# Start-up of the trunk: first two modulation slices, first norm's sum of squares, and ScalarE table order

A Trainium2 kernel in raw Bass, reviewed for correctness before it was run.

## The reference

~~~python
import math
import jax, jax.numpy as jnp
from jax import lax
import numpy as np
D_MODEL = 1024
BATCH = 1
SEQ = 512
DEPTH = 2
N_MIXERS = 2
D_FF = 2816
EPS = 1e-6
A_HEADS = 4
A_DK = 128
A_DV = 256
A_QK = A_HEADS * A_DK
A_V = A_HEADS * A_DV
A_CONV = 4
A_CHUNK = 64
A_PROJ = 2 * A_QK + 2 * A_V + 2 * A_HEADS
B_HEADS = 4
B_DH = 128
B_DV = 2 * B_DH
B_QK = B_HEADS * 2 * B_DH
B_V = B_HEADS * B_DV
B_PROJ = 2 * B_QK + B_V
ROPE_THETA = 500000.0
ROPE_DIM = B_DH // 4
Q_BLOCK = 128
N_A = (DEPTH + 1) // 2
N_B = DEPTH // 2
kernel_name = "hybrid_mlstm_diffattn_macaron_adaln"
def rmsnorm(x, g):
    x32 = x.astype(jnp.float32)
    y = x32 * lax.rsqrt(jnp.mean(x32 * x32, -1, keepdims=True) + EPS)
    return (y * g.astype(jnp.float32)).astype(x.dtype)
def modulate(x, g, shift, scale):
    return rmsnorm(x, g) * (1.0 + scale[:, None, :]) + shift[:, None, :]
def swiglu(h, w13, w2):
    gate, up = jnp.split(h @ w13, 2, axis=-1)
    return (jax.nn.silu(gate) * up) @ w2
def rope_partial(x, cos, sin):
    half = ROPE_DIM // 2
    c = cos[:, :, None, None, :]
    s = sin[:, :, None, None, :]
    x1 = x[..., :half]
    x2 = x[..., half:ROPE_DIM]
    return jnp.concatenate([x1 * c - x2 * s, x2 * c + x1 * s, x[..., ROPE_DIM:]], axis=-1)
def mlstm_cell(q, k, v, log_i, log_f):
    nb, H, S, dk = q.shape
    dv = v.shape[-1]
    L = A_CHUNK
    nc = S // L
    def to_chunks(t):
        return jnp.moveaxis(t.reshape(nb, H, nc, L, *t.shape[3:]), 2, 0)
    xs = tuple(to_chunks(t) for t in (q, k, v, log_i, log_f))
    causal = jnp.tril(jnp.ones((L, L), dtype=bool))
    def step(carry, inp):
        C, n, m = carry
        qc, kc, vc, ic, fc = inp
        b = jnp.cumsum(fc, axis=-1)
        a = b + m[..., None]
        dlog = jnp.where(causal, b[..., :, None] - b[..., None, :] + ic[..., None, :], -jnp.inf)
        m_t = jnp.maximum(a, dlog.max(-1))
        dw = jnp.exp(dlog - m_t[..., None])
        inter = jnp.exp(a - m_t)
        s = jnp.einsum('bhtd,bhsd->bhts', qc, kc) * dw
        num = inter[..., None] * jnp.einsum('bhtd,bhvd->bhtv', qc, C) + jnp.einsum('bhts,bhsv->bhtv', s, vc)
        den = inter * jnp.einsum('bhtd,bhd->bht', qc, n) + s.sum(-1)
        h = num / jnp.maximum(jnp.abs(den), jnp.exp(-m_t))[..., None]
        b_last = b[..., -1]
        wlog = b_last[..., None] - b + ic
        m_new = jnp.maximum(b_last + m, wlog.max(-1))
        decay = jnp.exp(b_last + m - m_new)
        w = jnp.exp(wlog - m_new[..., None])
        C_new = decay[..., None, None] * C + jnp.einsum('bhs,bhsv,bhsd->bhvd', w, vc, kc)
        n_new = decay[..., None] * n + jnp.einsum('bhs,bhsd->bhd', w, kc)
        return (C_new, n_new, m_new), h
    init = (jnp.zeros((nb, H, dv, dk), jnp.float32),
            jnp.zeros((nb, H, dk), jnp.float32),
            jnp.zeros((nb, H), jnp.float32))
    _, hs = lax.scan(step, init, xs)
    return jnp.moveaxis(hs, 0, 2).reshape(nb, H, S, dv)
def mlstm_mixer(h, w_in, conv_w, conv_b, b_if, norm_g, w_out):
    nb, S, _ = h.shape
    p = h @ w_in
    qk, v, o, gates = jnp.split(p, [2 * A_QK, 2 * A_QK + A_V, 2 * A_QK + 2 * A_V], axis=-1)
    qk = lax.conv_general_dilated(qk, conv_w[:, None, :], window_strides=(1,),
                                  padding=[(A_CONV - 1, 0)],
                                  dimension_numbers=('NWC', 'WIO', 'NWC'),
                                  feature_group_count=2 * A_QK) + conv_b
    qk = jax.nn.silu(qk)
    q, k = jnp.split(qk, 2, axis=-1)
    def heads(t, d):
        return t.reshape(nb, S, A_HEADS, d).transpose(0, 2, 1, 3).astype(jnp.float32)
    q = heads(q, A_DK)
    k = heads(k, A_DK) * (A_DK ** -0.5)
    v = heads(v, A_DV)
    gates = (gates + b_if).astype(jnp.float32).transpose(0, 2, 1)
    log_i = gates[:, :A_HEADS]
    log_f = jax.nn.log_sigmoid(gates[:, A_HEADS:])
    hh = mlstm_cell(q, k, v, log_i, log_f).transpose(0, 2, 1, 3)
    hh = hh * lax.rsqrt(jnp.mean(hh * hh, -1, keepdims=True) + EPS)
    hh = hh.reshape(nb, S, A_V) * norm_g.astype(jnp.float32)
    y = (jax.nn.sigmoid(o.astype(jnp.float32)) * hh).astype(h.dtype)
    return y @ w_out
def diff_attn_mixer(h, cos, sin, w_in, lam, norm_g, w_out, lam_init):
    nb, S, _ = h.shape
    p = h @ w_in
    q, k, v = jnp.split(p, [B_QK, 2 * B_QK], axis=-1)
    q = rope_partial(q.reshape(nb, S, B_HEADS, 2, B_DH).astype(jnp.float32), cos, sin) * (B_DH ** -0.5)
    k = rope_partial(k.reshape(nb, S, B_HEADS, 2, B_DH).astype(jnp.float32), cos, sin)
    v = v.reshape(nb, S, B_HEADS, B_DV).astype(jnp.float32).transpose(0, 2, 1, 3)
    lf = lam.astype(jnp.float32)
    lam_full = jnp.exp(jnp.sum(lf[0] * lf[1])) - jnp.exp(jnp.sum(lf[2] * lf[3])) + lam_init
    q = q.transpose(0, 2, 3, 1, 4)
    k = k.transpose(0, 2, 3, 1, 4)
    n_blk = S // Q_BLOCK
    qb = jnp.moveaxis(q.reshape(nb, B_HEADS, 2, n_blk, Q_BLOCK, B_DH), 3, 0)
    k_idx = jnp.arange(S)
    def block(args):
        qblk, bi = args
        q_idx = bi * Q_BLOCK + jnp.arange(Q_BLOCK)
        s = jnp.einsum('bhcqd,bhckd->bhcqk', qblk, k)
        s = jnp.where(k_idx[None, :] <= q_idx[:, None], s, -jnp.inf)
        pr = jax.nn.softmax(s, axis=-1)
        a = pr[:, :, 0] - lam_full * pr[:, :, 1]
        return jnp.einsum('bhqk,bhkd->bhqd', a, v)
    o = lax.map(block, (qb, jnp.arange(n_blk)))
    o = jnp.moveaxis(o, 0, 2).reshape(nb, B_HEADS, S, B_DV).transpose(0, 2, 1, 3)
    o = o * lax.rsqrt(jnp.mean(o * o, -1, keepdims=True) + EPS) * norm_g.astype(jnp.float32) * (1.0 - lam_init)
    return o.reshape(nb, S, B_V).astype(h.dtype) @ w_out
def setup_inputs(seed: int = 0) -> dict:
    key = jax.random.key(seed)
    ks = jax.random.split(key, 24)
    f32 = jnp.float32
    def nrm(k, shape, scale):
        return jax.random.normal(k, shape, f32) * scale
    x = nrm(ks[0], (BATCH, SEQ, D_MODEL), 1.0)
    c = nrm(ks[1], (BATCH, D_MODEL), 1.0)
    offs = jax.random.randint(ks[2], (BATCH, 1), 0, 1024, dtype=jnp.int32)
    positions = (offs + jnp.arange(SEQ, dtype=jnp.int32)[None, :]).astype(jnp.int32)
    ada_w = nrm(ks[3], (DEPTH, D_MODEL, 9 * D_MODEL), 0.3 * D_MODEL ** -0.5)
    ada_base = jnp.zeros((DEPTH, 3, 3, D_MODEL), f32).at[:, :, 2, :].set(1.0)
    ada_b = (ada_base + nrm(ks[4], (DEPTH, 3, 3, D_MODEL), 0.02)).reshape(DEPTH, 9 * D_MODEL)
    norm_g = 1.0 + nrm(ks[5], (DEPTH, 3, D_MODEL), 0.02)
    ffn_w13 = nrm(ks[6], (DEPTH, 2, D_MODEL, 2 * D_FF), D_MODEL ** -0.5)
    ffn_w2 = nrm(ks[7], (DEPTH, 2, D_FF, D_MODEL), D_FF ** -0.5)
    a_w_in = nrm(ks[8], (N_A, D_MODEL, A_PROJ), D_MODEL ** -0.5)
    a_conv_w = nrm(ks[9], (N_A, A_CONV, 2 * A_QK), A_CONV ** -0.5)
    a_conv_b = nrm(ks[10], (N_A, 2 * A_QK), 0.02)
    i_bias = nrm(ks[11], (N_A, A_HEADS), 0.1)
    f_bias = jnp.linspace(3.0, 6.0, A_HEADS, dtype=f32)[None, :] + nrm(ks[12], (N_A, A_HEADS), 0.1)
    a_b_if = jnp.concatenate([i_bias, f_bias], axis=-1)
    a_norm_g = 1.0 + nrm(ks[13], (N_A, A_V), 0.02)
    a_w_out = nrm(ks[14], (N_A, A_V, D_MODEL), A_V ** -0.5)
    b_w_in = nrm(ks[15], (N_B, D_MODEL, B_PROJ), D_MODEL ** -0.5)
    b_lam = nrm(ks[16], (N_B, 4, B_DH), 0.1)
    b_norm_g = 1.0 + nrm(ks[17], (N_B, B_DV), 0.02)
    b_w_out = nrm(ks[18], (N_B, B_V, D_MODEL), B_V ** -0.5)
    final_g = 1.0 + nrm(ks[19], (D_MODEL,), 0.02)
    return {"x": x, "c": c, "positions": positions, "ada_w": ada_w, "ada_b": ada_b,
            "norm_g": norm_g, "ffn_w13": ffn_w13, "ffn_w2": ffn_w2,
            "a_w_in": a_w_in, "a_conv_w": a_conv_w, "a_conv_b": a_conv_b, "a_b_if": a_b_if,
            "a_norm_g": a_norm_g, "a_w_out": a_w_out,
            "b_w_in": b_w_in, "b_lam": b_lam, "b_norm_g": b_norm_g, "b_w_out": b_w_out,
            "final_g": final_g}
def reference(x, c, positions, ada_w, ada_b, norm_g, ffn_w13, ffn_w2,
              a_w_in, a_conv_w, a_conv_b, a_b_if, a_norm_g, a_w_out,
              b_w_in, b_lam, b_norm_g, b_w_out, final_g):
    inv_freq = ROPE_THETA ** (-jnp.arange(0, ROPE_DIM, 2, dtype=jnp.float32) / ROPE_DIM)
    ang = positions.astype(jnp.float32)[..., None] * inv_freq
    cos, sin = jnp.cos(ang), jnp.sin(ang)
    cond = jax.nn.silu(c)
    for i in range(DEPTH):
        ada = (cond @ ada_w[i] + ada_b[i]).reshape(-1, 3, 3, D_MODEL)
        h = modulate(x, norm_g[i, 0], ada[:, 0, 0], ada[:, 0, 1])
        x = x + 0.5 * ada[:, 0, 2, None, :] * swiglu(h, ffn_w13[i, 0], ffn_w2[i, 0])
        h = modulate(x, norm_g[i, 1], ada[:, 1, 0], ada[:, 1, 1])
        j = i // N_MIXERS
        if i % N_MIXERS == 0:
            y = mlstm_mixer(h, a_w_in[j], a_conv_w[j], a_conv_b[j], a_b_if[j], a_norm_g[j], a_w_out[j])
        else:
            lam_init = 0.8 - 0.6 * math.exp(-0.3 * i)
            y = diff_attn_mixer(h, cos, sin, b_w_in[j], b_lam[j], b_norm_g[j], b_w_out[j], lam_init)
        x = x + ada[:, 1, 2, None, :] * y
        h = modulate(x, norm_g[i, 2], ada[:, 2, 0], ada[:, 2, 1])
        x = x + 0.5 * ada[:, 2, 2, None, :] * swiglu(h, ffn_w13[i, 1], ffn_w2[i, 1])
    return rmsnorm(x, final_g)
_drawn_inputs = setup_inputs
def setup_inputs(seed=0):
    import zlib
    import numpy as np
    out = dict(_drawn_inputs(seed))
    spreads = {}
    factors = {'a_conv_b': 8.0, 'a_norm_g': 12.773, 'b_norm_g': 23.937, 'final_g': 7.907}
    for name, (base, spread) in spreads.items():
        noise = np.random.default_rng([zlib.crc32(name.encode()), seed]).standard_normal(out[name].shape)
        drawn = base * np.exp(spread * noise) if base else spread * noise
        out[name] = __import__('jax').numpy.asarray(drawn.astype(out[name].dtype))
    for name, factor in factors.items():
        out[name] = (out[name] * factor).astype(out[name].dtype)
    return out
~~~

## The kernel before

This version passed the check below.

Parts that the change does not touch are left out, as marked.

~~~python
import math
from contextlib import ExitStack
import numpy as np
import concourse.bass as bass
from concourse import mybir
F32 = mybir.dt.float32
F32R = mybir.dt.float32r
I32 = mybir.dt.int32
ALU = mybir.AluOpType
ACT = mybir.ActivationFunctionType
AX = mybir.AxisListType
P = 128
D = 1024
S = 512
FF = 2816
KT = D // P
FT = FF // P
ST = S // P
HEADS = 4
DK = 128
DV = 256
TAPS = 4
EPS = 1e-6
LAYERS = 2
SUBS = 3 * LAYERS
ROPE_DIM = DK // 4
HALF = ROPE_DIM // 2
ROPE_THETA = 500000.0
LAM_INIT = 0.8 - 0.6 * math.exp(-0.3 * 1)
MASKED = -1e30
SLOTS = 4
RAWS = 2
# ... lines 33 to 36 left out
UNITS_FFN = N13 + NW2
UNITS_A = 8 + 1 + 8 + 8 + 8
UNITS_B = 16 + 8 + 8
U_F0 = 0
U_A = U_F0 + UNITS_FFN
U_F1 = U_A + UNITS_A
U_F2 = U_F1 + UNITS_FFN
U_B = U_F2 + UNITS_FFN
U_F3 = U_B + UNITS_B
U_END = U_F3 + UNITS_FFN
U_FFN = (U_F0, U_F1, U_F2, U_F3)
# ... lines 48 to 50 left out
T_A = more_uses(T_F0, *[N13 // 4] * 4)
T_A_OUT = more_uses(T_A, 10, 10, 10, 10)
T_F1 = more_uses(T_A_OUT, 2, 2, 3, 3)
T_F2 = more_uses(T_F1, *[N13 // 4] * 4)
T_B = more_uses(T_F2, *[N13 // 4] * 4)
T_B_OUT = more_uses(T_B, 10, 10, 18, 18)
T_F3 = more_uses(T_B_OUT, 2, 2, 3, 3)
T_FFN = (T_F0, T_F1, T_F2, T_F3)
O_FFN = ((0, 0), (10, 9), (15, 13), (29, 26))
O_A = (5, 4)
O_B = (20, 17)
O_A_OUT = more_uses(O_A, 4, 4)
O_B_OUT = more_uses(O_B, 8, 8)
N_FFN = (0, 2, 3, 5)
SQUARES = (KT + 1, KT + 4, KT + 1, KT + 1, KT + 4, KT + 1)
SQ_BASE = tuple(sum(SQUARES[:r]) for r in range(SUBS))
ADD_BASE = tuple(SQ_BASE[r] + r for r in range(SUBS))
Q_IN = (0, 16, 40, 56, 72, 96, 112)
HALVES = tuple(SQ_BASE[r] - KT * r for r in range(SUBS))
Q_A_OUT = 32
Q_B_OUT = 88
QK_TILE = tuple(8 * (r % 4 // 2) + 2 * (r // 4) + r % 2 for r in range(16))
H2 = S // 2
LATE_FFN = 5
LATE_MIXER = (0, 3, 5, 7)
SLICES = 9 * LAYERS
EARLY = 2
ADA_F0 = 8
ADA_F1 = SLICES - EARLY - ADA_F0
COLS = {}
# ... lines 81 to 85 left out
N_COLS = _n
TWO_PI = 2.0 * math.pi
# ... lines 88 to 95 left out
def build_trunk(nc, xT, cols, gate_bias, rope_rows, positions, ada, w13, w2, wa, wb, out):
    ctx = ExitStack()
    with ctx:
        def sem(name):
            return ctx.enter_context(nc.semaphore(name))
# ... lines 101 to 148 left out
        row_max = place("row_max", [P, 2, 2])
        row_sum = place("row_sum", [P, 2, 2])
        row_inv = place("row_inv", [P, 2, 2])
        bg_col = place("bg_col", [P, 2])
        assert top[0] <= nc.sbuf_usable_end, (top[0], nc.sbuf_usable_end)
        def carve(parts, start, end):
            made = []
            for name, shape in parts:
                made.append(at(name, shape, F32, start))
                start += int(np.prod(shape[1:])) * 4
            assert start <= end, (parts, start - end)
            return made
        early_ada, x_sq, early_acc = carve(
            [("early_ada", [P, EARLY * KT, 1024]), ("x_sq", [P, KT, S]), ("early_acc", [P, 1024])],
            region, region_end)
        a_qk, a_v, a_o, a_h, neg_m, exp_m = carve(
            [("a_qk", [P, 8, S]), ("a_v", [P, ST, 1024]), ("a_o", [P, 8, S]), ("a_h", [P, 8, S]),
             ("neg_m", [P, HEADS, S]), ("exp_m", [P, HEADS, S])], region, region_end)
        rows = at("rows", [HEADS, 8, S], F32, region + 3 * 16384)
        WT_OFF = (0, 512, 896, 1152)
        a_wt = carve([("a_wt0", [P, 1280]), ("a_wt1", [P, 1280])], ada_region, region)
        b_qk, b_v, b_o, b_at0, b_at1, b_cos, b_sin, b_rot, b_tmp = carve(
            [("b_qk", [P, 16, S]), ("b_v", [P, ST, 1024]), ("b_o", [P, 8, S]),
             ("b_at0", [P, ST, S]), ("b_at1", [P, ST, S]),
             ("b_cos", [ROPE_DIM, S]), ("b_sin", [ROPE_DIM, S]), ("b_rot", [ROPE_DIM, S]),
             ("b_tmp", [ROPE_DIM, S])], region, region_end)
# ... lines 175 to 177 left out
        acc = ctx.enter_context(nc.psum_tensor("acc", [P, 4, S], F32))
        outp = ctx.enter_context(nc.psum_tensor("outp", [P, 2, S], F32))
        stat = ctx.enter_context(nc.psum_tensor("stat", [P, S], F32))
        aux = ctx.enter_context(nc.psum_tensor("aux", [P, S], F32))
# ... lines 182 to 187 left out
        out_free = [sem(f"out_free{i}") for i in range(2)]
        sq_done = sem("sq_done")
        sq_added = sem("sq_added")
        stat_done = sem("stat_done")
        std_ready = sem("std_ready")
        rstd_ready = sem("rstd_ready")
        rstd_spread = sem("rstd_spread")
        scale_ready = sem("scale_ready")
        gate_ready = sem("gate_ready")
        src_ready = sem("src_ready")
        act_hi_ready = sem("act_hi_ready")
        act_lo_ready = sem("act_lo_ready")
        g_hi_ready = sem("g_hi_ready")
        g_lo_ready = sem("g_lo_ready")
        early_loaded = [sem(f"early_loaded{i}") for i in range(4)]
        ada_loaded = [sem(f"ada_loaded{i}") for i in range(2)]
        ada_used = sem("ada_used")
        early_used = sem("early_used")
        colsum_done = sem("colsum_done")
        ada_ready = sem("ada_ready")
        col_loaded = sem("col_loaded")
        small_loaded = sem("small_loaded")
        pos_loaded = sem("pos_loaded")
        x_loaded = sem("x_loaded")
        cond_ready = sem("cond_ready")
        pool_consts = sem("pool_consts")
        dve_consts = sem("dve_consts")
        lam_mul_ready = sem("lam_mul_ready")
        lam_sum_done = sem("lam_sum_done")
        lam_exp_ready = sem("lam_exp_ready")
        lam_ready = sem("lam_ready")
        a_qk_ready = sem("a_qk_ready")
# ... lines 220 to 269 left out
        def _(sp):
            def load_unit(u, src, n=1024, wait=None):
                base, more = u
                if wait is not False:
                    sp.wait_ge(lo_ready, base + more - RAWS + 1)
                sp.dma_start(raw[base % RAWS][:, 0:n], src).then_inc(raw_loaded[base % RAWS], 16)
            def load_ada(sl, first, more=0):
                for k in range(first, first + 4):
                    a = (sl - EARLY) * KT + k
                    if a >= 2:
                        sp.wait_ge(ada_used, a + more * KT - 1)
                    sp.dma_start(ada_raw[k % 2][:, :], ada[EARLY * KT + a + more * KT])\
                      .then_inc(ada_loaded[k % 2], 16)
            def ffn(p, ada_first, ada_steps):
                U = U_FFN[p]
                last = FT // 2 - 1
                def load13(n, more=0):
                    load_unit((U + n, 4 * more), w13[p * N13 + n + 4 * more],
                              wait=None if U + n >= RAWS else False)
                def load2(o, m, more=0):
                    n, k0 = W2_SPLIT[m] * P, W2_START[m] * P
# ... lines 291 to 299 left out
                if ada_steps:
                    step(0, 0, True)
                    with sp.Fori(0, min(ada_steps, last) - 1) as i:
                        step(1, i, True)
                done = min(ada_steps, last)
                if done < last:
                    with sp.Fori(0, last - done) as i:
                        step(done, i, False)
                for j in range(2):
                    load2(0, 2 * j)
                    load2(0, 2 * j + 1)
                    if ada_steps > last:
                        load_ada(ada_first + last, 4 * j)
                with sp.Fori(0, KT - 1) as o:
                    for m in range(4):
                        load2(1, m, o)
            for c in range(4):
                sp.dma_start(early_ada[:, 4 * c:4 * c + 4, :],
                             ada[4 * c:4 * c + 4].rearrange("u p n -> p u n")).then_inc(early_loaded[c], 16)
            ffn(0, EARLY, ADA_F0)
            with sp.Fori(0, (UNITS_A - 1) // 4) as i:
                for k in range(4):
                    load_unit((U_A + k, 4 * i), wa[4 * i + k])
            load_unit((U_A + UNITS_A - 1, 0), wa[UNITS_A - 1])
            ffn(1, EARLY + ADA_F0, ADA_F1)
            ffn(2, 0, 0)
            sp.wait_ge(ada_ready, SLICES)
            sp.dma_start(pos_i[:, :], positions.broadcast_to([ROPE_DIM, S])).then_inc(pos_loaded, 16)
            with sp.Fori(0, UNITS_B // 4) as i:
                for k in range(4):
                    load_unit((U_B + k, 4 * i), wb[4 * i + k])
            ffn(3, 0, 0)
            for half in range(2):
                for k in (0, 4):
                    sp.wait_ge(src_ready, Q_IN[SUBS] + 8 * half + k + 4)
                    sp.dma_start(out[k:k + 4, :, tok(half)].rearrange("k p s -> p k s"),
                                 x[:, k:k + 4, tok(half)]).then_inc(stored, 16)
            sp.wait_ge(stored, 16 * 4)
        @block.gpsimd
        def _(pool):
            pool.memset(ident[:, :], 0.0).then_inc(pool_step, 1)
            pool.memset(mask_st[:, :], 0.0).then_inc(pool_step, 1)
            pool.memset(mask_ts[:, :], 0.0).then_inc(pool_step, 1)
            pool.memset(select[:, :, :], 0.0).then_inc(pool_step, 1)
            pool.memset(ones[:, :], 1.0).then_inc(pool_consts, 1)
            pool.memset(eps[:, :], EPS).then_inc(pool_consts, 1)
            pool.wait_ge(pool_step, 4)
            pool.affine_select(out=ident[:, :], in_=ident[:, :], compare_op=ALU.not_equal, fill=1.0,
                               base=0, pattern=[[-1, P]], channel_multiplier=1).then_inc(pool_consts, 1)
# ... lines 349 to 355 left out
            def low_part(base, more, n=1024):
                pool.wait_ge(hi_ready, base + more + 1)
                s = base % SLOTS
                pool.tensor_tensor(w_lo[s][:, 0:n], raw[base % RAWS][:, 0:n],
                                   w_hi[s][:, 0:n].bitcast(F32), ALU.subtract).then_inc(lo_ready, 1)
            def group_loop(U, n):
                with pool.Fori(0, n) as i:
                    for k in range(4):
                        low_part(U + k, 4 * i)
            def ffn(p):
                group_loop(U_FFN[p], N13 // 4)
                with pool.Fori(0, KT) as o:
                    for m in range(4):
                        low_part(U_FFN[p] + N13 + m, 4 * o, W2_SPLIT[m] * P)
            ffn(0)
            group_loop(U_A, (UNITS_A - 1) // 4)
            low_part(U_A + UNITS_A - 1, 0)
            ffn(1)
            ffn(2)
            group_loop(U_B, UNITS_B // 4)
            ffn(3)
        @block.tensor
        def _(pe):
            def three(bank, a_hi, a_lo, b_hi, b_lo, start, stop):
                pe.matmul(bank, a_hi, b_hi, start=start, stop=False)
                pe.matmul(bank, a_hi, b_lo, start=False, stop=False)
                return pe.matmul(bank, a_lo, b_hi, start=False, stop=stop)
# ... lines 383 to 429 left out
                    s = u % SLOTS
                    pe.wait_ge(lo_ready, u + 1)
                    for tt in range(ST):
                        if m == 0:
                            take_acc(T, first + tt)
                        for k in (2 * m, 2 * m + 1):
                            last = v_product(acc[:, tt, :], tt, k, s)
                    last.then_inc(unit_done, 1)
            def v_product(bank, tt, k, s):
                t, n = slice(tt * P, tt * P + P), k % 2 * 512
                return three(bank, h_hi[:, k, t], h_lo[:, k, t], w_hi[s][:, n:n + 512],
                             w_lo[s][:, n:n + 512], k == 0, k == KT - 1)
            def colsum(sums, n):
                for t in range(KT):
                    last = pe.matmul(aux[:, t:t + 1], sums[:, t * P:(t + 1) * P], ones[:, 0:1],
                                     start=True, stop=True)
                last.then_inc(colsum_done, 1)
            def norm_sum(n, half):
                r = n - 1
                if r >= 0:
                    pe.wait_ge(sq_added, ADD_BASE[r] + 1 + (KT if half == 0 else SQUARES[r]))
                for j in (2 * half, 2 * half + 1):
                    t = slice(j * P, (j + 1) * P)
                    if r >= 0:
                        last = pe.matmul(stat[:, j:j + 1], sumsq[:, t], ones[:, 0:1], start=True, stop=True)
                        continue
                    for k in range(KT):
                        pe.wait_ge(sq_done, k + 1)
                        last = pe.matmul(stat[:, j:j + 1], x_sq[:, k, t], ones[:, 0:1],
                                         start=k == 0, stop=k == KT - 1)
                last.then_inc(stat_done, 1)
            def spread_rstd(n, half):
                pe.wait_ge(rstd_ready, 2 * n + half + 1)
                pe.matmul(rstd_bank(half), ones[:, :], rstd[:, tok(half)], start=True, stop=True)\
                  .then_inc(rstd_spread, 1)
            def ffn(p, ada_first, ada_steps):
                U, T, W = U_FFN[p], T_FFN[p], U_FFN[p] + N13
                first_group(U, T, N_FFN[p])
                def step(i, more, with_ada):
                    for k in range(4):
                        pe.wait_ge(acc_free[k], T[k] + i + more)
                        unit(U + 4 * i + k, 4 * more, acc[:, k, :])
                        if k == 2 and with_ada:
                            pe.wait_ge(ada_used, 8 * (ada_first - EARLY + i + more))
                            pe.wait_ge(ada_ready, ada_first + i - 1 + more)
                            colsum(ada_acc, 0)
                if ada_steps:
                    n = min(ada_steps, FT // 2 - 1)
                    with pe.Fori(0, n) as i:
                        step(1, i, True)
                    if n + 1 < FT // 2:
                        with pe.Fori(0, FT // 2 - 1 - n) as i:
                            step(n + 1, i, False)
                    if n < ada_steps:
                        pe.wait_ge(ada_used, 8 * (ada_first - EARLY + ada_steps))
                        pe.wait_ge(ada_ready, ada_first + ada_steps - 1)
                        colsum(ada_acc, 0)
                else:
                    with pe.Fori(0, FT // 2 - 1) as i:
                        step(1, i, False)
                def out_tile(j, bank, t, use, more=0, hold=False, between=lambda m: None):
                    pe.wait_ge(out_free[bank], O_FFN[p][bank] + 1 + use + more)
                    for m in range(4):
                        base = W + 4 * j + m
                        pe.wait_ge(lo_ready, base + 1 + 8 * more)
                        pe.wait_ge(g_lo_ready, FT * p + W2_START[m] + W2_SPLIT[m])
                        for b in range(W2_SPLIT[m]):
                            kt = W2_START[m] + b
                            last = three(outp[:, bank, t], *block_of(base % SLOTS, b),
# ... lines 499 to 520 left out
            def out_projection(U, T, O, q, n, before):
                out_first_group(U, T, q, before)
                for half in range(2):
                    t = tok(half)
                    for s in range(4, 8):
# ... lines 526 to 532 left out
                        for k in range(KT):
                            last = three(bank, *block_of((U + s) % SLOTS, k),
                                         h_hi[:, k, t], h_lo[:, k, t], k == 0, k == KT - 1)
                        last.then_inc(unit_done if half else half_done, 1)
                        if half and s == 4:
                            norm_sum(n, 0)
                        if half and s == 5:
                            spread_rstd(n, 0)
            def mixer_a():
                U, T = U_A, T_A
                first_group(U, T, 1)
                for s in range(4, 8):
                    take_acc(T, s)
                    unit(U + s, 0, acc[:, s % 4, :])
                pe.wait_ge(ada_ready, EARLY + ADA_F0)
                unit(U + 8, 0, aux[:, :])
                v_half(U + 9, T, 8)
# ... lines 550 to 561 left out
                def scores(h):
                    for j in range(ST):
                        take_acc(T, 24 + 4 * h + j)
                        pe.matmul(acc[:, j, 0:S - j * P], a_qk[:, 4 + h, j * P:(j + 1) * P],
                                  a_qk[:, h, j * P:S], start=True, stop=True).then_inc(st_done, 1)
                def mix(h):
                    pe.wait_ge(out_free[0], O_A[0] + h + 1)
# ... lines 569 to 631 left out
            def mixer_b():
                U, T = U_B, T_B
# ... lines 634 to 707 left out
                        head_sum(n // 4 - 1)
                    if n in (8, 12):
                        spread_inverse(n // 4 - 2)
                mix(2)
                turn(15)
                mix(3)
                head_sum(2)
                def before_two():
                    spread_inverse(2)
                    head_sum(3)
                out_projection(U + 24, T_B_OUT, O_B_OUT, Q_B_OUT, 5, {2: before_two, 4: lambda: spread_inverse(3)})
            pe.wait_ge(pool_consts, 6)
            norm_sum(0, 0)
            norm_sum(0, 1)
            pe.wait_ge(lam_mul_ready, 1)
            pe.matmul(aux[:, 16:18], ones[:, :], lam_mul[:, :], start=True, stop=True).then_inc(lam_sum_done, 1)
            pe.wait_ge(lam_exp_ready, 1)
            pe.wait_ge(early_used, KT)
            colsum(ada_acc, 0)
            pe.wait_ge(early_used, 2 * KT)
            pe.wait_ge(ada_ready, 1)
            colsum(early_acc, 1)
            spread_rstd(0, 0)
            ffn(0, EARLY, ADA_F0)
            mixer_a()
            ffn(1, EARLY + ADA_F0, ADA_F1)
            ffn(2, 0, 0)
            mixer_b()
            ffn(3, 0, 0)
        @block.scalar
        def _(act):
            def high_part(base, more=0, n=1024):
                act.wait_ge(raw_loaded[base % RAWS], 16 * (base // RAWS + 1) + (16 // RAWS) * more)
                if base >= SLOTS:
                    act.wait_ge(unit_done, base + more - SLOTS + 1)
                act.activation(w_hi[base % SLOTS][:, 0:n], raw[base % RAWS][:, 0:n], ACT.Copy)\
                   .then_inc(hi_ready, 1)
            def split_high(q, k, t=slice(0, S), bias=None):
                act.wait_ge(src_ready, q + 1)
                if bias is None:
                    ins = act.activation(h_hi[:, k, t], buf[k % 2][:, t], ACT.Copy)
                else:
                    ins = act.activation(h_hi[:, k, t], buf[k % 2][:, t], ACT.Identity,
                                         bias=bias[:, k:k + 1])
                ins.then_inc(act_hi_ready, 1)
            def root(n, half):
                act.wait_ge(stat_done, 2 * n + half + 1)
                act.activation(std_col[:, 2 * half:2 * half + 2], stat[:, 2 * half:2 * half + 2], ACT.Sqrt,
                               bias=eps[:, 0:1], scale=1.0 / D).then_inc(std_ready, 1)
            def norm(n, U, between):
                root(n, 0)
                if n == 0:
                    root(n, 1)
                else:
                    high_part(U)
                act.wait_ge(ada_ready, 3 * n + 1)
                for k in range(KT):
                    if k in between:
                        between[k]()
# ... lines 767 to 773 left out
                for k in range(KT):
                    split_high(Q_IN[n] + KT + k, k, tok(1), ada_v[:, 3 * n, :])
            def square(r, i, xs, t=slice(0, S), more=0):
                act.wait_ge(sq_added, ADD_BASE[r] + i + 1 + more)
                act.activation(sq[:, t], xs, ACT.Square).then_inc(sq_done, 1)
            def ffn(p):
                U, T, r = U_FFN[p], T_FFN[p], N_FFN[p]
                def step(i, more):
                    for j in range(2):
                        u, f = U + 4 * i + 2 * j, 2 * i + j
                        F = FT * p + f
# ... lines 785 to 798 left out
                W = U + N13
# ... lines 800 to 832 left out
            def mixer_a():
                U, T = U_A, T_A
# ... lines 835 to 839 left out
                act.wait_ge(f_arg_ready, 1)
                act.activation(rows[:, 5, :], rows[:, 3, :], ACT.Exp).then_inc(act_step, 1)
                act.wait_ge(act_step, 1)
                act.activation(rows[:, 6, :], rows[:, 5, :], ACT.Ln, bias=1.0).then_inc(f_log_ready, 1)
                v_evac(U + 9, a_v, 0)
                v_evac(U + 13, a_v, 1)
                act.wait_ge(m_rows_ready, 1)
                act.activation(rows[:, 6, :], rows[:, 5, :], ACT.Exp, scale=-1.0).then_inc(em_row_ready, 1)
                def keep_rows(n, dst):
                    for h in range(HEADS):
                        act.wait_ge(spread_done, 4 * n + h + 1)
                        act.activation(dst[:, h, :], acc[:, h, :], ACT.Copy).then_inc(acc_free[h], 1)
                def o_gate(t):
                    act.wait_ge(unit_done, U + 17 + t + 1)
                    act.activation(a_o[:, t, :], stat[:, :], ACT.Tanh, scale=0.5).then_inc(a_o_ready, 1)
                def decays(h):
                    act.wait_ge(diag_ready, h + 1)
                    if h >= 2:
                        act.wait_ge(av_done, h - 1)
                    for j in range(ST):
# ... lines 860 to 863 left out
                        if j < ST - 1:
                            ins = act.activation(a_wt[h % 2][:, o + P:o + S - j * P],
                                                 neg_m[:, h, (j + 1) * P:S], ACT.Exp, bias=u)
                    ins.then_inc(decay_ready, 1)
                def head_square(h):
                    for d in range(2):
# ... lines 870 to 928 left out
            def mixer_b():
                U, T = U_B, T_B
                def keep_qk(t, bank):
                    act.activation(b_qk[:, QK_TILE[t], :], acc[:, bank, :], ACT.Copy,
                                   scale=DK ** -0.5 if QK_TILE[t] < 8 else 1.0).then_inc(acc_free[bank], 1)
                for t in range(4):
                    high_part(U + t + 4)
# ... lines 936 to 980 left out
                def keep_factor(h):
                    act.wait_ge(b_inv_spread, h + 1)
                    act.activation(b_qk[:, 9 + 2 * h, :], aux[:, :], ACT.Copy).then_inc(b_factor_ready, 1)
                for n in range(4 * HEADS):
                    keep_chunk(n)
# ... lines 986 to 1007 left out
                    if k == 3:
                        keep_factor(2)
                        head_root(3)
                    if k == 5:
                        keep_factor(3)
                return out_projection(U + 24, T_B_OUT, O_B_OUT, 4)
            act.dma_start(col[:, :], cols).then_inc(col_loaded, 16)
            act.dma_start(x[:, :, :], xT).then_inc(x_loaded, 16)
            act.dma_start(gbias[:, :], gate_bias).then_inc(small_loaded, 16)
            act.dma_start(rope_row[:, :], rope_rows).then_inc(small_loaded, 16)
            act.wait_ge(col_loaded, 16)
            act.activation(cond[:, :], col[:, COLS["c"]:COLS["c"] + KT], ACT.Silu).then_inc(cond_ready, 1)
            act.wait_ge(x_loaded, 16)
            for k in range(KT):
                act.activation(x_sq[:, k, :], x[:, k, :], ACT.Square).then_inc(sq_done, 1)
            act.wait_ge(lam_sum_done, 1)
            act.activation(lam_exp[:, :], aux[:, 16:18], ACT.Exp).then_inc(lam_exp_ready, 1)
            act.wait_ge(pool_consts, 6)
            for u in range(SLOTS):
                high_part(u)
            norm(0, U_F0, {})
            norm(1, U_A, ffn(0))
            norm(2, U_F1, mixer_a())
            norm(3, U_F2, ffn(1))
            norm(4, U_B, ffn(2))
            norm(5, U_F3, mixer_b())
            between = ffn(3)
            root(SUBS, 0)
            between[LATE_FFN]()
            root(SUBS, 1)
        @block.vector
        def _(dve):
            chain = [0]
            def link(ins):
                chain[0] += 1
                ins.then_inc(dve_step, 1)
                dve.wait_ge(dve_step, chain[0])
            def colv(name, k, n=1):
                return col[:, COLS[name] + k:COLS[name] + k + n]
            def lows(q, bias, make, t=slice(0, S)):
                def low(k):
                    dve.wait_ge(act_hi_ready, q + k + 1)
# ... lines 1050 to 1052 left out
                    else:
                        ins = dve.scalar_tensor_tensor(out=h_lo[:, k, t], in0=buf[k % 2][:, t],
                                                       scalar=bias[:, k:k + 1], in1=hi,
                                                       op0=ALU.add, op1=ALU.subtract)
                    ins.then_inc(act_lo_ready, 1)
                for k in range(KT + 1):
                    if k < KT:
# ... lines 1060 to 1090 left out
            def prepare_residual(r, factor):
                dve.wait_ge(ada_ready, 3 * r + 3)
                dve.tensor_scalar(gate_col[:, :], ada_v[:, 3 * r + 2, :], factor, None, ALU.mult)\
                   .then_inc(gate_ready, 1)
                dve.memset(sumsq[:, :], 0.0).then_inc(sq_added, 1)
                dve.wait_ge(gate_ready, r + 1)
            def residual(r, i, o, bank, free, t=slice(0, S), more=0, dyn=None):
                xs = x[:, o, t] if dyn is None else x[:, bass.ds(dyn, 1), :].rearrange("p a s -> p (a s)")
                g = gate_col[:, o:o + 1] if dyn is None else gate_col[:, bass.ds(dyn, 1)]
                dve.scalar_tensor_tensor(out=xs, in0=bank, scalar=g, in1=xs, op0=ALU.mult, op1=ALU.add)\
                   .then_inc(free, 1)
                dve.wait_ge(sq_done, KT + SQ_BASE[r] + i + 1 + more)
                dve.wait_ge(sq_added, ADD_BASE[r] + i + 1 + more)
                dve.tensor_tensor(sumsq[:, t], sumsq[:, t], sq[:, t], ALU.add).then_inc(sq_added, 1)
            def ada_evac(sl, more=0):
                dve.wait_ge(colsum_done, sl + 1 + more)
                if isinstance(more, int):
                    dst, b = ada_v[:, sl + more, :], colv("ada_b", (sl + more) * KT, KT)
                else:
                    dst = ada_v[:, bass.ds(more + sl, 1), :].rearrange("p a s -> p (a s)")
                    b = col[:, bass.ds(8 * more + COLS["ada_b"] + sl * KT, KT)]
                dve.tensor_tensor(dst, aux[:, 0:KT], b, ALU.add).then_inc(ada_ready, 1)
            def ada_half(sl, first, more=0):
                for k in range(first, first + 4):
                    a = (sl - EARLY) * KT + k
                    dve.wait_ge(ada_loaded[k % 2], 16 * (a // 2 + 1) + 64 * more)
                    if k == 0:
                        dve.wait_ge(colsum_done, sl + more)
                        ins = dve.tensor_scalar(ada_acc[:, :], ada_raw[0][:, :], cond[:, 0:1], None, ALU.mult)
                    else:
                        dve.wait_ge(ada_used, a + 8 * more)
                        ins = dve.scalar_tensor_tensor(out=ada_acc[:, :], in0=ada_raw[k % 2][:, :],
                                                       scalar=cond[:, k:k + 1], in1=ada_acc[:, :],
                                                       op0=ALU.mult, op1=ALU.add)
                    ins.then_inc(ada_used, 1)
            def ffn(p, ada_first, ada_steps):
                U, T, r = U_FFN[p], T_FFN[p], N_FFN[p]
                def step(i, more, halves, evac):
                    for j in range(2):
                        u, f = U + 4 * i + 2 * j, 2 * i + j
                        F = FT * p + f
# ... lines 1132 to 1165 left out
                W = U + N13
# ... lines 1167 to 1196 left out
            def mixer_a():
                U, T = U_A, T_A
                for t in range(8):
# ... lines 1200 to 1205 left out
                    for back in range(1, TAPS):
# ... lines 1207 to 1209 left out
                        if back < TAPS - 1:
                            link(ins)
                    ins.then_inc(acc_free[t % 4], 1)
                dve.wait_ge(unit_done, U + 9)
                dve.wait_ge(small_loaded, 32)
                R = [rows[:, n, :] for n in range(8)]
                dve.tensor_scalar(R[0], aux[0:HEADS, :], gbias[:, 0:1], None, ALU.add).then_inc(dve_step, 1)
                link(dve.tensor_copy(R[1], aux[32:32 + HEADS, :]))
                chain[0] += 1
                dve.wait_ge(dve_step, chain[0])
                link(dve.tensor_scalar(R[2], R[1], gbias[:, 1:2], None, ALU.add))
                dve.tensor_scalar(R[4], R[2], 0.0, None, ALU.min).then_inc(dve_step, 1)
                chain[0] += 1
                dve.scalar_tensor_tensor(out=R[3], in0=R[2], scalar=-1.0, in1=R[2],
# ... lines 1224 to 1230 left out
                link(dve.tensor_scalar(R[4], R[3], -1.0, None, ALU.mult))
                dve.tensor_tensor(R[5], R[1], R[3], ALU.add).then_inc(m_rows_ready, 1)
                v_evac(U + 9, a_v, 0)
                v_evac(U + 13, a_v, 1)
                dve.wait_ge(u_turned, 1)
                dve.tensor_copy(u_col[:, :], stat[:, 0:ST * HEADS]).then_inc(u_col_ready, 1)
                def diagonal(h):
                    read_out(dve, T, 16 + h)
# ... lines 1239 to 1252 left out
                def heads_out(h):
# ... lines 1254 to 1258 left out
                    dve.wait_ge(dve_step, chain[0])
                    dve.tensor_tensor(rstd[:, :], aux[:, :], rstd[:, :], ALU.max).then_inc(den_read, 1)
                    dve.wait_ge(den_read, h + 1)
                    link(dve.reciprocal(sq[:, :], rstd[:, :]))
# ... lines 1263 to 1313 left out
            def trig_tables():
# ... lines 1315 to 1325 left out
                link(dve.tensor_scalar(A, A, math.pi * (1 - 2.0 ** -22), -math.pi * (1 - 2.0 ** -22),
                                       ALU.min, ALU.max))
                dve.tensor_scalar(Sn, A, rope_row[:, 1:2], None, ALU.mult).then_inc(trig_arg, 1)
                link(dve.scalar_tensor_tensor(out=B, in0=A, scalar=-1.0, in1=A, op0=ALU.mult, op1=ALU.min))
                dve.tensor_scalar(C, B, math.pi / 2, None, ALU.add).then_inc(trig_arg, 1)
            def mixer_b():
                U, T = U_B, T_B
# ... lines 1333 to 1338 left out
                def rope(t):
# ... lines 1340 to 1344 left out
                    link(dve.tensor_tensor(b_rot[:, :], b_rot[:, :], b_sin[:, :], ALU.mult))
                    dve.tensor_tensor(q, b_tmp[:, :], b_rot[:, :], ALU.add).then_inc(rope_done, 1)
                    dve.wait_ge(rope_done, t + 1)
                def maxima(n):
# ... lines 1349 to 1355 left out
                def combine(n):
                    h, i = divmod(n, ST)
                    N = (i + 1) * P
# ... lines 1359 to 1364 left out
                    dve.scalar_tensor_tensor(out=pr[:, 0, 0:N], in0=pr[:, 0, 0:N], scalar=inv[:, 0:1],
                                             in1=pr[:, 1, 0:N], op0=ALU.mult, op1=ALU.add).then_inc(p_ready, 1)
                def keep(h):
                    dve.wait_ge(pv_done, h + 1)
# ... lines 1369 to 1396 left out
                def make(t):
# ... lines 1398 to 1404 left out
                    dve.scalar_tensor_tensor(out=buf[t % 2][:, :], in0=b_o[:, t, :],
                                             scalar=bg_col[:, t % 2:t % 2 + 1], in1=b_qk[:, 9 + 2 * h, :],
                                             op0=ALU.mult, op1=ALU.mult).then_inc(src_ready, 1)
                lows(Q_B_OUT, None, make)
                return out_projection(U + 24, 4)
            for j in range(2):
                dve.memset(outp[:, j, :], 0.0).then_inc(out_free[j], 1)
            link(dve.memset(rows_one[:, :], 1.0))
            dve.wait_ge(col_loaded, 16)
            lam = COLS["lam"]
            dve.tensor_tensor(lam_mul[:, :], col[:, lam:lam + 3:2], col[:, lam + 1:lam + 4:2], ALU.mult)\
               .then_inc(lam_mul_ready, 1)
            dve.wait_ge(lam_exp_ready, 1)
            link(dve.tensor_tensor(neg_lam[:, :], lam_exp[:, 1:2], lam_exp[:, 0:1], ALU.subtract))
            dve.tensor_scalar(neg_lam[:, :], neg_lam[:, :], LAM_INIT, None, ALU.subtract).then_inc(lam_ready, 1)
            dve.wait_ge(cond_ready, 1)
            for sl, sums in enumerate((ada_acc, early_acc)):
                for k in range(KT):
                    n = sl * KT + k
                    if n % 4 == 0:
                        dve.wait_ge(early_loaded[n // 4], 16)
                    if k == 0:
                        ins = dve.tensor_scalar(sums[:, :], early_ada[:, n, :], cond[:, 0:1], None, ALU.mult)
                    else:
                        dve.wait_ge(early_used, n)
                        ins = dve.scalar_tensor_tensor(out=sums[:, :], in0=early_ada[:, n, :],
                                                       scalar=cond[:, k:k + 1], in1=sums[:, :],
                                                       op0=ALU.mult, op1=ALU.add)
                    ins.then_inc(early_used, 1)
            ada_evac(0)
            ada_evac(1)
            dve.wait_ge(pool_consts, 6)
            norm(0, {})
            norm(1, ffn(0, EARLY, ADA_F0))
            norm(2, mixer_a())
            norm(3, ffn(1, EARLY + ADA_F0, ADA_F1))
            norm(4, ffn(2, 0, 0))
            norm(5, mixer_b())
            between = ffn(3, 0, 0)
            for half in range(2):
                if half:
# ... lines 1446 to 1459 left out
def kernel(**inputs):
# ... lines 1461 to 1492 left out
    aps = [nc.dram_tensor(k, v.shape, mybir.dt.from_np(v.dtype), kind="ExternalInput").ap()
           for k, v in arrays.items()]
    out = nc.dram_tensor("out", (KT, P, S), F32, kind="ExternalOutput").ap()
# ... lines 1496 to 1499 left out
~~~

## The change

The change shortens the path to the first norm. Modulation slice 0 is now contracted directly on TensorE by accumulating `early_ada` against `cond`, while VectorE prepares only slice 1 in `ada_acc`, so `early_acc` goes away and the early loads are cut into eight pieces that can be consumed sooner. GpSimd folds the eight `x_sq` planes into `sumsq`, so the first norm needs four column matmuls like every later norm. On ScalarE the lambda exponential moves ahead of the squares, and the Sqrt table is loaded early.

~~~diff
--- before.py
+++ after.py
@@ -157,10 +157,10 @@
                 made.append(at(name, shape, F32, start))
                 start += int(np.prod(shape[1:])) * 4
             assert start <= end, (parts, start - end)
             return made
-        early_ada, x_sq, early_acc = carve(
-            [("early_ada", [P, EARLY * KT, 1024]), ("x_sq", [P, KT, S]), ("early_acc", [P, 1024])],
+        early_ada, x_sq = carve(
+            [("early_ada", [P, EARLY * KT, 1024]), ("x_sq", [P, KT, S])],
             region, region_end)
         a_qk, a_v, a_o, a_h, neg_m, exp_m = carve(
             [("a_qk", [P, 8, S]), ("a_v", [P, ST, 1024]), ("a_o", [P, 8, S]), ("a_h", [P, 8, S]),
              ("neg_m", [P, HEADS, S]), ("exp_m", [P, HEADS, S])], region, region_end)
@@ -198,12 +198,13 @@
         act_hi_ready = sem("act_hi_ready")
         act_lo_ready = sem("act_lo_ready")
         g_hi_ready = sem("g_hi_ready")
         g_lo_ready = sem("g_lo_ready")
-        early_loaded = [sem(f"early_loaded{i}") for i in range(4)]
+        early_loaded = [sem(f"early_loaded{i}") for i in range(EARLY * KT // 2)]
         ada_loaded = [sem(f"ada_loaded{i}") for i in range(2)]
         ada_used = sem("ada_used")
         early_used = sem("early_used")
+        x_sq_added = sem("x_sq_added")
         colsum_done = sem("colsum_done")
         ada_ready = sem("ada_ready")
         col_loaded = sem("col_loaded")
         small_loaded = sem("small_loaded")
@@ -312,11 +313,11 @@
                         load_ada(ada_first + last, 4 * j)
                 with sp.Fori(0, KT - 1) as o:
                     for m in range(4):
                         load2(1, m, o)
-            for c in range(4):
-                sp.dma_start(early_ada[:, 4 * c:4 * c + 4, :],
-                             ada[4 * c:4 * c + 4].rearrange("u p n -> p u n")).then_inc(early_loaded[c], 16)
+            for c in range(EARLY * KT // 2):
+                sp.dma_start(early_ada[:, 2 * c:2 * c + 2, :],
+                             ada[2 * c:2 * c + 2].rearrange("u p n -> p u n")).then_inc(early_loaded[c], 16)
             ffn(0, EARLY, ADA_F0)
             with sp.Fori(0, (UNITS_A - 1) // 4) as i:
                 for k in range(4):
                     load_unit((U_A + k, 4 * i), wa[4 * i + k])
@@ -366,8 +367,14 @@
                 group_loop(U_FFN[p], N13 // 4)
                 with pool.Fori(0, KT) as o:
                     for m in range(4):
                         low_part(U_FFN[p] + N13 + m, 4 * o, W2_SPLIT[m] * P)
+            pool.wait_ge(sq_done, 2)
+            pool.tensor_tensor(sumsq[:, :], x_sq[:, 0, :], x_sq[:, 1, :], ALU.add).then_inc(x_sq_added, 1)
+            for k in range(2, KT):
+                pool.wait_ge(sq_done, k + 1)
+                pool.wait_ge(x_sq_added, k - 1)
+                pool.tensor_tensor(sumsq[:, :], sumsq[:, :], x_sq[:, k, :], ALU.add).then_inc(x_sq_added, 1)
             ffn(0)
             group_loop(U_A, (UNITS_A - 1) // 4)
             low_part(U_A + UNITS_A - 1, 0)
             ffn(1)
@@ -438,26 +445,22 @@
             def v_product(bank, tt, k, s):
                 t, n = slice(tt * P, tt * P + P), k % 2 * 512
                 return three(bank, h_hi[:, k, t], h_lo[:, k, t], w_hi[s][:, n:n + 512],
                              w_lo[s][:, n:n + 512], k == 0, k == KT - 1)
-            def colsum(sums, n):
+            def colsum(sums):
                 for t in range(KT):
                     last = pe.matmul(aux[:, t:t + 1], sums[:, t * P:(t + 1) * P], ones[:, 0:1],
                                      start=True, stop=True)
                 last.then_inc(colsum_done, 1)
             def norm_sum(n, half):
                 r = n - 1
                 if r >= 0:
                     pe.wait_ge(sq_added, ADD_BASE[r] + 1 + (KT if half == 0 else SQUARES[r]))
+                else:
+                    pe.wait_ge(x_sq_added, KT - 1)
                 for j in (2 * half, 2 * half + 1):
-                    t = slice(j * P, (j + 1) * P)
-                    if r >= 0:
-                        last = pe.matmul(stat[:, j:j + 1], sumsq[:, t], ones[:, 0:1], start=True, stop=True)
-                        continue
-                    for k in range(KT):
-                        pe.wait_ge(sq_done, k + 1)
-                        last = pe.matmul(stat[:, j:j + 1], x_sq[:, k, t], ones[:, 0:1],
-                                         start=k == 0, stop=k == KT - 1)
+                    last = pe.matmul(stat[:, j:j + 1], sumsq[:, j * P:(j + 1) * P], ones[:, 0:1],
+                                     start=True, stop=True)
                 last.then_inc(stat_done, 1)
             def spread_rstd(n, half):
                 pe.wait_ge(rstd_ready, 2 * n + half + 1)
                 pe.matmul(rstd_bank(half), ones[:, :], rstd[:, tok(half)], start=True, stop=True)\
@@ -471,9 +474,9 @@
                         unit(U + 4 * i + k, 4 * more, acc[:, k, :])
                         if k == 2 and with_ada:
                             pe.wait_ge(ada_used, 8 * (ada_first - EARLY + i + more))
                             pe.wait_ge(ada_ready, ada_first + i - 1 + more)
-                            colsum(ada_acc, 0)
+                            colsum(ada_acc)
                 if ada_steps:
                     n = min(ada_steps, FT // 2 - 1)
                     with pe.Fori(0, n) as i:
                         step(1, i, True)
@@ -482,9 +485,9 @@
                             step(n + 1, i, False)
                     if n < ada_steps:
                         pe.wait_ge(ada_used, 8 * (ada_first - EARLY + ada_steps))
                         pe.wait_ge(ada_ready, ada_first + ada_steps - 1)
-                        colsum(ada_acc, 0)
+                        colsum(ada_acc)
                 else:
                     with pe.Fori(0, FT // 2 - 1) as i:
                         step(1, i, False)
                 def out_tile(j, bank, t, use, more=0, hold=False, between=lambda m: None):
@@ -716,18 +719,24 @@
                     spread_inverse(2)
                     head_sum(3)
                 out_projection(U + 24, T_B_OUT, O_B_OUT, Q_B_OUT, 5, {2: before_two, 4: lambda: spread_inverse(3)})
             pe.wait_ge(pool_consts, 6)
-            norm_sum(0, 0)
-            norm_sum(0, 1)
             pe.wait_ge(lam_mul_ready, 1)
             pe.matmul(aux[:, 16:18], ones[:, :], lam_mul[:, :], start=True, stop=True).then_inc(lam_sum_done, 1)
             pe.wait_ge(lam_exp_ready, 1)
+            pe.wait_ge(cond_ready, 1)
+            for c in range(KT // 2):
+                pe.wait_ge(early_loaded[c], 16)
+            for t in range(KT):
+                for k in range(KT):
+                    last = pe.matmul(aux[:, t:t + 1], early_ada[:, k, t * P:(t + 1) * P], cond[:, k:k + 1],
+                                     start=k == 0, stop=k == KT - 1)
+            last.then_inc(colsum_done, 1)
+            norm_sum(0, 0)
+            norm_sum(0, 1)
             pe.wait_ge(early_used, KT)
-            colsum(ada_acc, 0)
-            pe.wait_ge(early_used, 2 * KT)
             pe.wait_ge(ada_ready, 1)
-            colsum(early_acc, 1)
+            colsum(ada_acc)
             spread_rstd(0, 0)
             ffn(0, EARLY, ADA_F0)
             mixer_a()
             ffn(1, EARLY + ADA_F0, ADA_F1)
@@ -750,9 +759,9 @@
                     ins = act.activation(h_hi[:, k, t], buf[k % 2][:, t], ACT.Identity,
                                          bias=bias[:, k:k + 1])
                 ins.then_inc(act_hi_ready, 1)
             def root(n, half):
-                act.wait_ge(stat_done, 2 * n + half + 1)
+                act.wait_ge(stat_done, 2 * n + half + 1 if n else 2)
                 act.activation(std_col[:, 2 * half:2 * half + 2], stat[:, 2 * half:2 * half + 2], ACT.Sqrt,
                                bias=eps[:, 0:1], scale=1.0 / D).then_inc(std_ready, 1)
             def norm(n, U, between):
                 root(n, 0)
@@ -1016,13 +1025,14 @@
             act.dma_start(gbias[:, :], gate_bias).then_inc(small_loaded, 16)
             act.dma_start(rope_row[:, :], rope_rows).then_inc(small_loaded, 16)
             act.wait_ge(col_loaded, 16)
             act.activation(cond[:, :], col[:, COLS["c"]:COLS["c"] + KT], ACT.Silu).then_inc(cond_ready, 1)
+            act.wait_ge(lam_sum_done, 1)
+            act.activation(lam_exp[:, :], aux[:, 16:18], ACT.Exp).then_inc(lam_exp_ready, 1)
+            act.preload_act_table(ACT.Sqrt)
             act.wait_ge(x_loaded, 16)
             for k in range(KT):
                 act.activation(x_sq[:, k, :], x[:, k, :], ACT.Square).then_inc(sq_done, 1)
-            act.wait_ge(lam_sum_done, 1)
-            act.activation(lam_exp[:, :], aux[:, 16:18], ACT.Exp).then_inc(lam_exp_ready, 1)
             act.wait_ge(pool_consts, 6)
             for u in range(SLOTS):
                 high_part(u)
             norm(0, U_F0, {})
@@ -1417,21 +1427,19 @@
             dve.wait_ge(lam_exp_ready, 1)
             link(dve.tensor_tensor(neg_lam[:, :], lam_exp[:, 1:2], lam_exp[:, 0:1], ALU.subtract))
             dve.tensor_scalar(neg_lam[:, :], neg_lam[:, :], LAM_INIT, None, ALU.subtract).then_inc(lam_ready, 1)
             dve.wait_ge(cond_ready, 1)
-            for sl, sums in enumerate((ada_acc, early_acc)):
-                for k in range(KT):
-                    n = sl * KT + k
-                    if n % 4 == 0:
-                        dve.wait_ge(early_loaded[n // 4], 16)
-                    if k == 0:
-                        ins = dve.tensor_scalar(sums[:, :], early_ada[:, n, :], cond[:, 0:1], None, ALU.mult)
-                    else:
-                        dve.wait_ge(early_used, n)
-                        ins = dve.scalar_tensor_tensor(out=sums[:, :], in0=early_ada[:, n, :],
-                                                       scalar=cond[:, k:k + 1], in1=sums[:, :],
-                                                       op0=ALU.mult, op1=ALU.add)
-                    ins.then_inc(early_used, 1)
+            for k in range(KT):
+                if k % 2 == 0:
+                    dve.wait_ge(early_loaded[(KT + k) // 2], 16)
+                if k == 0:
+                    ins = dve.tensor_scalar(ada_acc[:, :], early_ada[:, KT, :], cond[:, 0:1], None, ALU.mult)
+                else:
+                    dve.wait_ge(early_used, k)
+                    ins = dve.scalar_tensor_tensor(out=ada_acc[:, :], in0=early_ada[:, KT + k, :],
+                                                   scalar=cond[:, k:k + 1], in1=ada_acc[:, :],
+                                                   op0=ALU.mult, op1=ALU.add)
+                ins.then_inc(early_used, 1)
             ada_evac(0)
             ada_evac(1)
             dve.wait_ge(pool_consts, 6)
             norm(0, {})
~~~

## The check

The check is the build for the chip, then a run in the instruction-level simulator with its race detector on. The run must end, and the outputs must be finite and agree with the reference within bounds. The ways it can end:

A. it passes
B. a data race: two accesses to the same memory (SBUF, PSUM or DRAM) that nothing orders, a PSUM bank conflict among them
C. a semaphore race: a wait that different increments can meet, or an increment or clear that is not ordered with a wait and can change what the wait sees
D. deadlock or hang: instructions wait on each other for ever, whether the build finds the cycle, the simulator stops, or the run times out
E. NaN or inf turns up in an output or on the way
F. wrong values: finite, but they differ from the reference by more than the check allows
G. a read of memory that was never written or still holds another tile's data, or an access out of bounds
H. the build refuses the kernel: no space, an operand or instruction that the hardware rules do not allow, or a check of the builder such as low-precision accumulation
I. the chip stops the program with an error

## The review, before the run

**`sumsq`, the buffer with a new writer.** GpSimd writes it. The first add waits `sq_done` 2. Add k waits `sq_done` k+1 and `x_sq_added` k-1. Before add k exactly k-1 adds have been issued (k=2: one; k=7: six), so each in-place add waits for the one before. The Trainium skill's GPSIMD reference requires such a wait where another core's partitions are read, and here it exists regardless. The total is 1+6 = 7, and TensorE waits `x_sq_added, KT - 1` = 7. The next writer is VectorE's `dve.memset(sumsq[:, :], 0.0)` in `prepare_residual(0)`. It follows the first norm, through `stat_done`, `root`, `std_ready` and the rstd chain. `sumsq` looks like persistent storage, though its placement is not shown.

**`stat` bank.** The old order put `norm_sum(0, 1)` before `lam_sum_done`, which ScalarE awaited before `root`. That edge is gone, so ScalarE could have read columns 0:2 while TensorE wrote columns 2:4 of the same bank. The new `2 * n + half + 1 if n else 2` parses as a wait of 2 for both roots of n=0, which closes this. Other n are unchanged.

**`aux` bank.**
- The lambda matmul writes columns 16:18, ScalarE reads them, and TensorE waits `lam_exp_ready` before the slice 0 matmuls.
- Each column t is a closed group of eight (`start=k == 0, stop=k == KT - 1`) before the next opens. A later start clears only bits, as the skill's PSUM page says, and leaves finished columns' data.
- `ada_evac(0)` reads after `colsum_done` 1, while TensorE works in `stat`. `colsum(ada_acc)` waits `ada_ready` 1.
- `ada_evac(1)` precedes the `rstd_ready` increment in VectorE order, as before.

**Early loads.** DMA c fills units 2c and 2c+1. TensorE waits c=0..3 (units 0–7). VectorE waits `(KT + k) // 2` at even k, giving 4..7 (units 8–15). Each semaphore has one DMA, so no two transfers share a count.

**`ada_acc`.** `early_used` now ends at 8, and the visible waits ask at most 8. The next overwrite, `ada_half(2, 0)`, waits `colsum_done` 2, which is the colsum that reads it. The count at entry to `ffn(0)` is still 2.

**Reuse of the region.** Later occupants overlay `early_ada` and `x_sq`. GpSimd's reads reach TensorE through `x_sq_added`, VectorE's through `early_used`, and TensorE's own reads precede every `unit_done`. ScalarE also waits `ada_ready` 1 in `norm(0)`. Old lifetimes are covered.

**Other lost edges.** VectorE used to be behind the `x` load through `lam_exp_ready`. Now it is behind it through ScalarE's squares, `stat_done`, `std_ready` and the rstd spread, all before `x` is scaled.

**Deadlock.**
- ScalarE needs `lam_sum_done`, which needs `pool_consts` 6 (issued before GpSimd's new wait) and `lam_mul_ready`, which needs only `col_loaded`.
- The squares then release GpSimd, which releases `norm_sum`.
- VectorE's `ada_evac(0)` needs only the slice 0 matmuls. `ada_evac(1)` needs `norm_sum` and `early_used` 8, both independent of it.
- Raw units 2 and 3 wait on `lo_ready`. GpSimd reaches `low_part` after the adds, and ScalarE has finished the squares before its first `high_part`. No cycle.

**Numerics and layout.** `early_ada[:, k, t*P:(t+1)*P]` as stationary against `cond[:, k:k+1]` gives the sum over p and k, in the same (m, t) layout as the old multiply plus colsum. All operands appear to be fp32. Only the engine that forms the products and the summation order change.

**Semaphores and space.** Five more semaphores and one fewer 4 KiB buffer. Both visible `colsum` callers in `ffn` dropped the second argument.

**Least trusted.** `act.preload_act_table(ACT.Sqrt)` does not appear elsewhere in the visible code, so its existence and any operand rule cannot be confirmed. If it only loads a table it is harmless: a function absent from the active set gets its own load before it. Hidden uses of `early_used` or an alias of `sumsq` are the remaining unknowns.

Chances: A 86%, B 4%, C 1%, D 2%, E 1%, F 1%, G 1%, H 4%, I 0%.

Forecast: A.

## The result

The version passed the check.

## An earlier try

An earlier version of this change failed with a data race:

~~~text
PsumBankConflict: PSUM bank conflict (core 0): Activation READ(stat) and the earlier PE WRITE(stat) both use PSUM bank 6, partitions 0-31, and nothing orders them: the earlier instruction is PE instruction #69 and engine Activation is only synchronized with PE instructions through #67. Two engines may not access one 2048-byte PSUM bank within the same 32-partition quadrant at the same time, reads included and whether or not their bytes overlap (here partitions 0-127 on PE and 0-127 on Activation): the bank is one single-ported RAM per partition and the hardware does not arbitrate. On trn2 the NEFF runs to completion and NRT reports TRAINIUM_NC_ERROR_TYPE_PSUM_COLLISION (NRT_EXEC_COMPLETED_WITH_ERR, code 1004), a colliding read can return corrupted data and a colliding Activation or DVE write is mostly dropped; measured for every pairing of a PE write, an Activation read or write and a DVE read or write in one block, clean across quadrants and across banks. Order the two with a semaphore wait, or put them on different banks. (neuron-cc's scheduler fences such pairs, in a pass concourse does not run; Tile serializes the accesses to each PSUM bank.)
[cut]
~~~

From that version to this one:

~~~diff
--- before.py
+++ after.py
@@ -754,19 +754,19 @@
             def split_high(q, k, t=slice(0, S), bias=None):
                 act.wait_ge(src_ready, q + 1)
                 if bias is None:
                     ins = act.activation(h_hi[:, k, t], buf[k % 2][:, t], ACT.Copy)
                 else:
                     ins = act.activation(h_hi[:, k, t], buf[k % 2][:, t], ACT.Identity,
                                          bias=bias[:, k:k + 1])
                 ins.then_inc(act_hi_ready, 1)
             def root(n, half):
-                act.wait_ge(stat_done, 2 * n + half + 1)
+                act.wait_ge(stat_done, 2 * n + half + 1 if n else 2)
                 act.activation(std_col[:, 2 * half:2 * half + 2], stat[:, 2 * half:2 * half + 2], ACT.Sqrt,
                                bias=eps[:, 0:1], scale=1.0 / D).then_inc(std_ready, 1)
             def norm(n, U, between):
                 root(n, 0)
                 if n == 0:
                     root(n, 1)
                 else:
                     high_part(U)
                 act.wait_ge(ada_ready, 3 * n + 1)
~~~

## Why

**The `stat` bank decides it.** The new order on TensorE is the lambda matmul, the slice 0 matmuls, `norm_sum(0, 0)`, then `norm_sum(0, 1)`. ScalarE's `root(0, 0)` waits on `stat_done` and reads `stat[:, 0:2]`.

Before the change both norm sums came first. ScalarE waited `lam_sum_done`, which TensorE signals after both, so no later wait had to cover the second half. Moving the lambda matmul to the front removed that edge.

The earlier try shows the result. It differs from the passing version only in `root`, where it waited `2 * n + half + 1`, which is 1 for the first root. The tool reported ScalarE reading `stat` while "only synchronized with PE instructions through #67" against a write at #69.

Counting matmuls from 1, with waits not counted and nothing issued earlier, the lambda matmul is #1. Slice 0 is 8 × 8 matmuls, #2 to #65. `norm_sum(0, 0)` is #66 and #67, and `norm_sum(0, 1)` is #68 and #69. The numbers fit a wait met by the first half while the second half writes the same bank. The columns differ, but the bank and the quadrants are shared.

`2 * n + half + 1 if n else 2` makes both roots of n=0 wait for 2, and the race is gone.

**`aux`.** TensorE waits `lam_exp_ready` before it overwrites the bank that ScalarE reads. `ada_evac(0)` waits `colsum_done` 1. TensorE works in `stat` meanwhile and takes `pe.wait_ge(ada_ready, 1)` before `colsum(ada_acc)`. Dropping that wait would let TensorE write `aux` while VectorE reads it (not run).

**Accumulation in slice 0.** The loop over `t` is outside the loop over `k`, so one column's group closes before the next opens. By the Trainium skill's PSUM page, `start` clears the written-bits of the whole bank in the quadrants it writes. With the loops swapped, on the chip the seven later starts at k=0 would clear the bits of columns 0 to 6. There, at k=1 those columns would be overwritten, and their k=0 term lost (not run).

**`sumsq`.** Seven adds raise `x_sq_added` to 7, and TensorE waits `KT - 1` = 7. Add k waits for k-1, so no add starts before the previous one is complete. VectorE's later `memset` comes after `dve.wait_ge(ada_ready, 3 * r + 3)`. Slice 2 reaches that count only after a colsum that TensorE issues behind both norm sums.

**`ada_acc`.** It now holds slice 1. VectorE overwrites it in `ada_half(2, 0)`, which waits `colsum_done` 2. The second increment is the colsum that reads it.

**No cycle.** In code order, GpSimd issues its `pool_consts` increments before it waits `sq_done`. TensorE waits `pool_consts` 6 ahead of the lambda matmul, and ScalarE waits `lam_sum_done` ahead of the squares. Had the new adds stood before the constants, GpSimd would wait for squares, ScalarE for the lambda sum, and TensorE for GpSimd's constants, for ever (not run).

**Not settled.** No run takes out any line other than the `root` wait, so the other places rest on reading plus the pass. Whether the new order is faster is not shown. The placement of `sumsq` and the definition of `rstd_bank` are in lines left out.

## On a chip

The pass covers the simulator only; no chip run is shown. The skill's ScalarE page reports measured errors of up to 165 ULP for exp and 58 for sqrt over inputs in [1,2) on trn2; with no chip run shown, the margin to the reference on silicon stays open. If an unordered `stat` access had remained and the two accesses had overlapped in time, then by the skill's PSUM page the run would finish with status 1004 and possibly corrupted reads.

## The review in hindsight

The review was right, and the deciding step was its `stat` paragraph: "That edge is gone, so ScalarE could have read columns 0:2 while TensorE wrote columns 2:4 of the same bank." It asked what the old order had guaranteed through `lam_sum_done`, found the guarantee lost, and then read the conditional in `root` as its replacement. The earlier try fails at exactly this place with the condition missing.

The closing doubt about `act.preload_act_table(ACT.Sqrt)` was fair, since no other use is visible; the pass shows that the build accepts it. The counts for `x_sq_added`, `early_loaded` and `early_used` hold when worked again. No real flaw was found.

## What to carry to other kernels

When an instruction that signals another engine is moved earlier in its queue, list everything that used to sit in front of it: each item may have been ordered for the waiter and may no longer be. For PSUM, compare by bank and quadrant, not by column, because one engine's read of finished columns still conflicts with another engine's write to other columns of the same bank and quadrant. Where two halves share a bank and quadrant, the first reader on another engine must wait for both halves' writes, or some other edge must order its read and the second half's write, whichever of the two comes first.
